# A change to a kernel

A Trainium2 kernel in raw Bass. Each change is traced through the code before it is run; then its result is given, and at the end why.

## The inputs

From the reference program:

~~~python
D_MODEL = 1024
BATCH = 1
SEQ = 128
DEPTH = 2
DEC_BATCH = 1
DEC_SEQ = 128
PAST_LEN = 128
GRID_W = 64
EPS = 1e-6
MIN_GATE = 1e-30
ROPE_BASE = 10000.0
Q_BLOCK = 128
H_DA = 8
DA_QK = 32
DA_V = 64
H_RET = 4
RET_DK = 64
RET_DV = 64
RET_CHUNK = 64
H_HG = 4
HG_DK = 64
HG_DV = 64
HG_CHUNK = 16
D_DA_QK = H_DA * 2 * DA_QK
D_DA_V = H_DA * DA_V
D_RET_QK = H_RET * RET_DK
D_RET_V = H_RET * RET_DV
D_HG_K = H_HG * HG_DK
D_HG_V = H_HG * HG_DV
IN_SPLITS = (D_DA_QK, D_DA_QK, D_DA_V,
             D_RET_QK, D_RET_QK, D_RET_V, D_RET_V,
             D_HG_K, D_HG_K, D_HG_K, D_HG_V, D_HG_V)
D_IN = 2 * D_DA_QK + D_DA_V + 2 * D_RET_QK + 2 * D_RET_V + 3 * D_HG_K + 2 * D_HG_V
D_MIX = D_DA_V + D_RET_V + D_HG_V
N_EXPERTS = 16
N_GROUPS = 4
EXPERTS_PER_GROUP = 4
TOP_K = 2
D_EXPERT = 512
MASKED_SCORE = -2.0
kernel_name = "hybrid_diffusion_prefix_step"
~~~

The reference program's inputs, by name, type and shape:

~~~text
x_prompt: float32 [1, 128, 1024]
x_sample: float32 [1, 128, 1024]
cache_k: float32 [1, 2, 128, 8, 2, 32]
cache_v: float32 [1, 2, 128, 8, 64]
state_ret: float32 [1, 2, 2, 4, 64, 64]
state_hgrn: float32 [1, 2, 2, 4, 64, 64]
c: float32 [1, 1024]
c_ctx: float32 [1024]
w_in: float32 [2, 1024, 3840]
w_out: float32 [2, 1024, 1024]
w_ada: float32 [2, 1024, 6144]
b_ada: float32 [2, 6144]
norm_mix: float32 [2, 1024]
norm_ffn: float32 [2, 1024]
da_qnorm: float32 [2, 32]
da_knorm: float32 [2, 32]
da_lambda: float32 [2, 4, 32]
da_subln: float32 [2, 64]
ret_decay: float32 [2, 2, 4]
ret_norm: float32 [2, 64]
hg_lb: float32 [2, 256]
hg_norm: float32 [2, 64]
w_router: float32 [1024, 16]
router_bias: float32 [16]
w_gate: float32 [2, 16, 1024, 512]
w_up: float32 [2, 16, 1024, 512]
w_down: float32 [2, 16, 512, 1024]
~~~

## The kernel

This version passes the check below. Parts that the changes do not touch are left out, as marked.

~~~python
import itertools
import math
from contextlib import ExitStack
import numpy as np
import concourse.bass as bass
from concourse import mybir
from concourse.alu_op_type import AluOpType as ALU
P = 128
D = 1024
KC = D // P
L = 2
NG = 2
D_IN = 3840
NH, DQ, DV = 8, 32, 64
HR, DR = 4, 64
NE, DE = 16, 512
KE = DE // P
SLOTS = 64
# ... lines 19 to 21 left out
RING = 8
N_SLOTS = 14
HOME = {"eP": 8, "wT": 9, "qc": 10, "ra": 11, "kd": 12, "late": 13}
# ... lines 25 to 29 left out
KH = KC // 2
BLK = 512
# ... lines 32 to 43 left out
def host_constants():
# ... lines 45 to 68 left out
    c["slot"] = np.tile(np.arange(SLOTS)[None], (P, 1))
# ... lines 70 to 75 left out
class Ledger:
# ... lines 77 to 88 left out
    def value(self, sem, where, n, cum, turn):
# ... lines 90 to 96 left out
        if t("T0"):
            rounds = turn if where[0] == "T" else cum[l + (where[0] == "A")]
# ... lines 99 to 102 left out
class Counts:
# ... lines 104 to 106 left out
        self.last = None
# ... lines 108 to 116 left out
    def before(self, sem, l=None):
        return self.value(sem, f"L{self.l if l is None else l}", 0)
    def of(self, *label, l=None):
        return self.sem(self.find(label, l)[0])
    def at(self, *label, l=None):
        return self.value(*self.find(label, l))
    def makes(self, *label):
        self.last = (label[0], *self.led.made(label[0], label))
        return self.sem(label[0])
    def last_value(self):
        return self.value(*self.last)
    def claim(self, b):
        where, n = self.led.made(f"bank{b}_claim")
        t = self.led.totals
        for w in SECTIONS:
            t[(f"bank{b}_free", w)] = t.get((f"bank{b}_full", w), 0)
        return self.value(f"bank{b}_free", where, n - 1)
    def fills(self, b, *label):
        self.led.made(f"bank{b}_full", label)
        return self.sem(f"bank{b}_full")
    def freed(self, read, *label):
        sem, where, n = self.find(read)
        sem = sem.replace("_full", "_free")
        if label:
            self.led.found[((where, self.led.turn) if where[0] == "T" else where, *label)] = (sem, where, n)
        self.last = (sem, where, n)
        return self.sem(sem)
    def bank(self, *read):
        return int(self.find(read)[0][4])
# ... lines 146 to 151 left out
def build(nc, io, known, final=False):
# ... lines 153 to 159 left out
    with ExitStack() as ctx:
        sems = {}
        def S(name):
            if name not in sems:
                sems[name] = ctx.enter_context(nc.semaphore(name))
            return sems[name]
        def sb(name, *shape):
            return ctx.enter_context(nc.sbuf_tensor(name, [P, *shape], f32))
        ps = ctx.enter_context(nc.psum_tensor("ps", [P, 8, BLK], f32))
# ... lines 169 to 172 left out
        hnT = sb("hnT", KC, NG * P)
        modX, modG = sb("modX", BLK), sb("modG", BLK)
        modTs = sb("modT", L, 4, KC, NG)
        C = {}
# ... lines 177 to 182 left out
        condT, silT, sile = sb("condT", NG, KC), sb("silT", KC, 32), sb("sile", NG, KC)
# ... lines 184 to 188 left out
        nrmTs = part(mods, 0, L * 2 * KC).rearrange("p (l a k) -> p l a k", l=L, a=2)
        badaTs = part(mods, L * 2 * KC, L * 4 * KC).rearrange("p (l a k) -> p l a k", l=L, a=4)
# ... lines 191 to 200 left out
        wrt, rbias = C["wrt"].rearrange("p (k e) -> p k e", k=KC), C["rbias"]
# ... lines 202 to 208 left out
        sq, late = sb("sq", D), sb("late", 4 * BLK + 64)
        t1, nsq = part(late, 0, D), part(late, D, BLK)
        rt = part(late, 3 * BLK, 14 * NG * NE).rearrange("p (i g e) -> p i g e", i=14, g=NG)
        stat = part(late, 4 * BLK - 64, NG * 64).rearrange("p (g n) -> p g n", g=NG)
        xy = sb("xy", 2, HR, NG * P)
        X, Y = xy[:, 0], xy[:, 1]
        fa = sb("fa", 2 * HR * NG * P)
        F = fa[:, 0:HR * NG * P].rearrange("p (h t) -> p h t", h=HR)
        A = fa[:, HR * NG * P:2 * HR * NG * P].rearrange("p (g h t) -> p g h t", g=NG, h=HR)
# ... lines 218 to 227 left out
        gt, seatno = sb("gt", NG, NE), sb("seatno", NG, NE)
        need = sb("need", 8)
# ... lines 230 to 240 left out
        seat, seatG, picked_token, seatT1 = (by_group(pf[:, 4 * D + i * NG * P:4 * D + (i + 1) * NG * P]) for i in range(4))
# ... lines 242 to 249 left out
        zeros = zero[:].bitcast(mybir.dt.bfloat16)
        def flat_slot(s):
            if s < RING:
                return ring[:, s].rearrange("p k n -> p (k n)")
            return (eP[:, 1], wT[:].rearrange("p a n -> p (a n)"), home_qc[:], home_ra[:], home_kd[:], late[:, 0:4 * BLK])[s - RING]
        kept = {"e0": eP[:, 0], "e1": eP[:, 1], "wT": flat_slot(HOME["wT"]), "kc": home_kc[:], "es": home_es[:],
                "hn": hnT[:].rearrange("p k t -> p (k t)"), "xy": xy[:].rearrange("p a h t -> p (a h t)"), "fa": fa[:]}
        def by_k(s, n):
            return flat_slot(s)[:, 0:KH * n].rearrange("p (k n) -> p k n", n=n)
        def tok(g):
            return slice(g * P, (g + 1) * P)
# ... lines 261 to 268 left out
        def passes(g):
            return (0,) if g == 0 else (0, 1)
        def eslot(g, p):
            return 0 if g == 0 else 1 - p
        gates_out = ap["gates"]
# ... lines 274 to 280 stand in the diff
        block = ctx.enter_context(nc.Block())
        def one(i):
            return slice(i, i + 1)
        def count_of_rounds(e, i):
            e.sem_inc(S("rounds_seen"), 1)
            return e.value_load(roundsi[0:1, one(i)], min_val=0, max_val=4 * L)
        @block.sync
        def _(sp):
# ... lines 289 to 291 left out
            for s in range(N_SLOTS):
                sp.sem_inc(c.makes(f"slot{s}_used"), 1)
            def load(dst_cols, src, s=None):
                if s is None:
                    s = n_loads[0] % RING
                    n_loads[0] += 1
                where, n = led.made(f"slot{s}_load")
                t = led.totals
                for w in SECTIONS:
                    t[(f"slot{s}_used", w)] = t.get((f"slot{s}_load", w), 0)
                sp.wait_ge(S(f"slot{s}_used"), c.value(f"slot{s}_used", where, n - 1))
                sp.dma_start(dst_cols(s), src).then_inc(S(f"slot{s}_loaded"), 16)
            def load_ada(l, what, k):
                wide = lambda s: ring[:, s:s + 1].rearrange("p o k n -> p o (k n)").rearrange("p o (v n) -> p o v n", v=2)
                a, b = ADA[what]
                load(wide, w_ada[:, one(l), k, a:b + 1:b - a])
            for l in range(L):
# ... lines 309 to 312 left out
                def first_loads(*labels, slots):
                    for label in labels:
                        sp.wait_ge(c.of(*label), c.at(*label))
                        sp.sem_inc(S("homes_seen"), 1)
                    led.where = f"T{l}"
                    for s in slots:
                        if s in FIRST_OF_TURN:
                            load(flat_slot, experts[FIRST_OF_TURN.index(s), 0], s)
                            led.made(f"slot{s}_load", n=TURNS // 2 - 1)
                        else:
                            load(flat_slot, experts[0, TURN_ORDER[l].index(s)], s)
                            led.made(f"slot{s}_load", n=TURNS - 1)
                    led.where = f"L{l}"
                def keep(home, *labels):
                    for label in labels:
# ... lines 328 to 336 stand in the diff
                        sp.wait_ge(S(f"{home}_spent"), c.cum[l])
# ... lines 338 to 343 stand in the diff
                    if l and name == "f":
                        for step in IN_CHANGE:
                            load_ada(*step)
                    for step in itertools.islice(steps, behind):
                        load_ada(*step)
                keep("fa", ("hkd",))
                for step in steps:
# ... lines 351 to 356 left out
                first_loads(slots=TURN_ORDER[l][1:5])
                keep("e0", ("wPT", 1, 1, 1))
                keep("wT", ("dao", 1, 1))
                first_loads(("ro", 1), slots=(HOME["ra"], HOME["kd"]))
                first_loads(slots=TURN_ORDER[l][7:9])
                keep("xy", ("x1", 1))
# ... lines 363 to 370 stand in the diff
                def turn_load(s, at, nth, uses):
                    sp.wait_ge(S(f"slot{s}_used"), led.value(f"slot{s}_used", f"T{l}", 0, c.cum, 0) + uses)
                    sp.dma_start(flat_slot(s), experts[nth, at].rearrange("i p m -> p (i m)")).then_inc(S(f"slot{s}_loaded"), 16)
                pairs = TURNS // 2
                with sp.Fori(pairs * c.cum[l] if l else 0, until) as q:
                    odd = sp.snap(q % pairs * 2 + 1)
                    even = sp.snap((q + 1) % pairs * 2)
# ... lines 378 to 383 left out
                    sp.wait_ge(S("blocks"), l + 2)
# ... lines 385 to 391 left out
        def _(pe):
            c = Counts(led, S)
            led.where = "start"
            n_slots, n_tr, owed = [0], [0], []
            def mm(*a, **k):
                ins = nc.tensor.matmul(*a, **k)
                return ins
            def pay(ins):
                if owed:
                    s = owed.pop(0)
                    ins.then_inc(S(f"{s}_spent" if s in KEPT else f"slot{s}_used"), 1)
                return ins
            def slot(s=None):
                if s is None:
                    s = n_slots[0] % RING
                    n_slots[0] += 1
                pe.wait_ge(S(f"slot{s}_loaded"), c.loads(s))
                return s
            def sweep(out, lhs, rhs, n, free_group=False):
                for k in range(n):
                    last = mm(out, lhs(k), rhs(k), start=(k == 0), stop=(k == n - 1), skip_group_check=free_group)
                    if k < n - 1:
                        pay(last)
                return last
            def step_pattern(i, d):
                return C["tri"][:, (2 * i + d) * P:(2 * i + d + 1) * P]
            def bank_of_transposes(label, sources, b=None):
# ... lines 419 to 421 left out
                pe.wait_ge(S(f"bank{b}_free"), c.claim(b))
                for i, src in enumerate(sources):
                    last = nc.tensor.transpose(ps[:, b, i * P:(i + 1) * P], src, C["ident"][:])
# ... lines 425 to 432 left out
            def stream_zeros(b, n):
                for _ in range(n):
                    mm(ps[:, b, :], zeros[:, 0:P], zeros[:, 0:BLK], start=True, stop=True, skip_group_check=True)
            def claim_for_norm():
                b = (0, 3)[n_tr[0] % 2]
                n_tr[0] += 1
                pe.wait_ge(S(f"bank{b}_free"), c.claim(b))
                return b
            def normalized_group(stage, factors, g, ahead=None, first=None):
                xv = xs[:, g].rearrange("p (k q) -> p k q", k=KC)
                for h in range(2):
# ... lines 444 to 448 left out
                        last = nc.tensor.transpose(ps[:, b, k * P:(k + 1) * P], xv[:, KH * h + k, :], C["ident"][:])
                        if k < KH - 1:
                            pay(last)
                    last.then_inc(c.fills(b, stage + "T", g, h), 1)
            def copied_group(stage, g):
                for h in range(2):
                    pe.wait_ge(c.of(stage + "S", g, h), c.at(stage + "S", g, h))
            for b in range(8):
                pe.sem_inc(c.makes(f"bank{b}_free"), 1)
            pe.wait_ge(c.of("silT"), c.at("silT"))
            ada_done = [0, 0]
            def ada_step(l, what, k):
                b = 1
                if k == 0:
                    pe.wait_ge(S(f"bank{b}_free"), c.claim(b))
                s = slot()
                cols = ring[:, s].rearrange("p k n -> p (k n)")
                for j in range(4):
                    last = mm(ps[32 * j:32 * j + 32, b, :], silT[:, k, :], cols[:, j * BLK:(j + 1) * BLK], start=(k == 0), stop=(k == KC - 1))
                    if not (k == KC - 1 and j == 3):
                        pay(last)
                owed.append(s)
                if k == KC - 1:
                    last.then_inc(c.fills(b, "ada", l, what), 1)
# ... lines 473 to 477 left out
            for l in range(L):
# ... lines 479 to 481 left out
                def modulation_by_feature(l, norm, b=0):
                    pe.wait_ge(c.of("modX", l, norm), c.at("modX", l, norm))
                    pe.wait_ge(S(f"bank{b}_free"), c.claim(b))
                    for k in range(KH):
                        last = nc.tensor.transpose(ps[:, b, k * P:(k + 1) * P], modX[:, k * P:(k + 1) * P], C["ident"][:])
                        if k < KH - 1:
                            pay(last)
                    last.then_inc(c.fills(b, "modT", l, norm), 1)
# ... lines 490 to 506 stand in the diff
                    label = ("hn1S", g, half) if l else (f"hn1S{g}", half)
                    pe.wait_ge(c.of(*label), c.at(*label))
                turn_of_banks = itertools.cycle((2, 3, 0))
                def next_bank():
                    b = next(turn_of_banks)
                    pe.wait_ge(S(f"bank{b}_free"), c.claim(b))
                    return b
                def by_head(name, p, ss):
                    b = next_bank()
                    for hl in range(2):
                        h = 2 * p + hl
                        for k in range(KC):
                            for d in range(2):
                                col = 64 * h + 256 * d
                                last = mm(ps[64 * d:64 * d + 64, b, 256 * hl:256 * (hl + 1)], by_k(ss[k // KH], 512)[:, k % KH, col:col + 64], hnT[:, k, :], start=(k == 0), stop=(k == KC - 1), skip_group_check=True)
                                if not (hl and k == KC - 1 and d):
                                    pay(last)
                    last.then_inc(c.fills(b, "projP", name, p), 1)
                    if p:
                        owed.extend(ss)
                def by_head_and_group(name, p, ss, b):
                    for g in range(NG):
                        if l and g:
                            normalized_group("hn1", "xn1", 1)
                        for hl in range(2):
                            h = 2 * p + hl
                            for k in range(KC):
                                if not hl and not k % KH:
                                    wait_for_input(g, k // KH)
                                for d in range(2):
                                    col = 64 * h + 256 * d
                                    last = mm(ps[64 * d:64 * d + 64, b, 256 * hl + P * g:256 * hl + P * (g + 1)], by_k(ss[k // KH], 512)[:, k % KH, col:col + 64], hnT[:, k, tok(g)], start=(k == 0), stop=(k == KC - 1), skip_group_check=True)
                                    if not (g and hl and k == KC - 1 and d):
                                        pay(last)
                    last.then_inc(c.fills(b, "projP", name, p), 1)
                def queries_by_head_pair(ss):
# ... lines 543 to 548 left out
                    last.then_inc(c.fills(b, "projP", "q"), 1)
                    owed.extend(ss)
                def by_head_pair(a, hp, ss, b=None):
                    b = next_bank() if b is None else b
                    for k in range(KC):
                        col = 256 * a + P * hp
# ... lines 555 to 622 left out
                def da_scores(g, p):
# ... lines 624 to 630 left out
                    for mi in range(nm):
                        m = p * nm + mi
                        for j in range(4):
# ... lines 634 to 636 left out
                            if mi == nm - 1:
                                last.then_inc(c.fills(4 + j, "score", g, p, j), 1)
# ... lines 639 to 644 left out
                def da_values(g, p):
# ... lines 646 to 656 left out
                    last.then_inc(c.fills(b, "dao", g, p), 1)
                def ret_scores(g):
                    for hl in range(2):
                        pe.wait_ge(S(f"bank{4 + 2 * g + hl}_free"), c.claim(4 + 2 * g + hl))
                    pe.wait_ge(c.of("projS", "r", 0), c.at("projS", "r", 0))
                    pe.wait_ge(c.of("projS", "r", 1), c.at("projS", "r", 1))
                    for hp in range(2):
                        for hl in range(2):
                            q = slice(64 * hl, 64 * hl + 64)
                            last = mm(ps[:, 4 + 2 * g + hl, hp * P:(hp + 1) * P], rkT[q, hp, tok(g)], rqT[q, hp, tok(g)], start=True, stop=True)
                            if hp:
                                last.then_inc(c.fills(4 + 2 * g + hl, "rS", g, hl), 1)
                def ret_values(g):
# ... lines 670 to 674 left out
                    for h in range(HR):
                        to = ps[:, b, h * DR:(h + 1) * DR]
                        last = mm(to, rA[:, g, h, :], proj[:, g, T_RV + h * DR:T_RV + (h + 1) * DR], start=True, stop=not g)
                        if g:
                            for d in range(2):
                                last = mm(to, rqi[:, d, h // 2, :], s0r[:, d, h, :], start=False, stop=(d == 1))
                    last.then_inc(c.fills(b, "ro", g), 1)
                blocks = {}
                def open_block(name):
                    blocks[name] = [slot(RING), slot(RING + 1)] if name == "f" else [slot(), slot()]
# ... lines 685 to 696 stand in the diff
                ada_behind("q")
                ss = open_block("a")
                b = by_token("a", 0, 0, ss)
                by_token("a", 0, 1, ss, b)
                b = by_token("a", 1, 0, ss)
# ... lines 702 to 770 left out
                def out_of(n, g):
                    ss = out_slots[n // 2]
                    b = 4 + 2 * (n % 2) + g
                    pe.wait_ge(S(f"bank{b}_free"), c.claim(b))
                    last = sweep(ps[:, b, 0:256], lambda k: hnT[:, k, tok(g)], lambda k: by_k(ss[k // KH], BLK)[:, k % KH, 256 * (n % 2):256 * (n % 2 + 1)], KC)
                    last.then_inc(c.fills(b, "out", n, g), 1)
# ... lines 777 to 787 left out
                copied_group("mix", 1)
                out_of(0, 1)
                out_of(1, 1)
                normalized_group("hn2", "xn2", 0)
                end_state(1, "h", T_GI)
# ... lines 793 to 800 stand in the diff
                for b in range(4, 8):
                    pe.wait_ge(S(f"bank{b}_free"), c.claim(b))
                    mm(ps[:, b, :], zeros[:, 0:P], zeros[:, 0:BLK], start=True, stop=False, skip_group_check=True)
                scores(1).then_inc(c.fills(2, "router"), 1)
                def row_bank(g, h):
                    bank_of_transposes(("rows", g, h), [hnT[:, 4 * h + k, g * P:(g + 1) * P] for k in range(4)])
# ... lines 807 to 811 left out
                pe.wait_ge(S("bank2_free"), c.claim(2))
# ... lines 813 to 819 left out
                last.then_inc(c.fills(2, "ahead"), 1)
# ... lines 821 to 823 left out
                pe.wait_ge(S("bank0_free"), c.claim(0))
                stream_zeros(0, 5)
                mm(ps[:, 0, :], zeros[:, 0:P], zeros[:, 0:BLK], start=True, stop=True).then_inc(c.fills(0, "idle"), 1)
                mm(ps[:, 0, :], zeros[:, 0:P], zeros[:, 0:BLK], start=True, stop=True).then_inc(S("bank0_free"), 1)
                pe.wait_ge(S("rounds"), l + 2)
                c.cum[l + 1] = count_of_rounds(pe, l + 1)
                with pe.Fori(c.cum[l], c.cum[l + 1]) as r:
# ... lines 831 to 833 left out
                    def gather():
                        led.turn = 0
                        pe.wait_ge(c.of("seat", 0), c.at("seat", 0))
                        for half in range(2):
                            pe.wait_ge(S(f"bank{half}_free"), c.claim(half))
# ... lines 839 to 843 left out
                            last.then_inc(c.fills(half, "xT", half), 1)
# ... lines 845 to 934 left out
        def _(dve):
            c = Counts(led, S)
            led.where = "start"
            tt, ts, stt = v.tensor_tensor, v.tensor_scalar, v.scalar_tensor_tensor
            step = ["dve_step"]
            def st(ins, *label):
                ins.then_inc(c.makes(*(label or (step[0],))), 1)
                dve.wait_ge(S(c.last[0]), c.last_value())
            def red(out, in_, op=ALU.add):
                return v.tensor_reduce(out=out, in_=in_, axis=AX, op=op)
            def cols(a, g, n, h=HR):
# ... lines 946 to 948 left out
            st(v.tensor_copy(roundsi[:], roundsf[:]), "rounds")
# ... lines 950 to 960 left out
            for l in range(L):
                c.l = l
                led.where = f"L{l}"
                modT = modTs[:, l]
                def normed(stage, g):
                    dve.wait_ge(c.of(stage + "r", g), c.at(stage + "r", g))
                    for h in range(2):
                        half = slice(h * BLK, (h + 1) * BLK)
                        st(ts(xs[:, g, half], x[:, g, half], stat[:, g, 2:3], None, ALU.mult), stage, g, h)
                def modulation_by_feature(l, norm):
                    dve.wait_ge(c.of("modT", l, norm), c.at("modT", l, norm))
                    b = c.bank("modT", l, norm)
                    strips = ps[:, b].rearrange("p (k j r) -> p j k r", k=KH, j=4)
                    for a in range(2):
                        at = 2 * norm + a
                        ins = tt(modTs[:, l, at].rearrange("p (h k) g -> p h k g", h=2), strips[:, 2 * a:2 * a + 2, :, 0:NG],
                                 badaTs[:, l, at].rearrange("p (h k o) -> p h k o", h=2, o=1).broadcast_to([P, 2, KH, NG]), ALU.add)
                    ins.then_inc(c.freed(("modT", l, norm)), 1)
                    dve.wait_ge(S(c.last[0]), c.last_value())
                    st(stt(out=modTs[:, l, 2 * norm + 1], in0=modTs[:, l, 2 * norm + 1], scalar=1.0, in1=nrmTs[:, l, norm].rearrange("p (k o) -> p k o", o=1).broadcast_to([P, KC, NG]), op0=ALU.add, op1=ALU.mult), "modS", l, norm)
# ... lines 981 to 983 left out
                def shifted(stage, a, halves):
                    dve.wait_ge(c.of("modS", l, a, l=l - (a == 0)), c.at("modS", l, a, l=l - (a == 0)))
                    for g, h in halves:
                        dve.wait_ge(c.of(stage + "T", g, h), c.at(stage + "T", g, h))
                        b = c.bank(stage + "T", g, h)
                        for k in range(4):
                            kc = 4 * h + k
                            ins = ts(hnT[:, kc, tok(g)], ps[:, b, k * P:(k + 1) * P], modT[:, 2 * a + 1, kc, one(g)], modT[:, 2 * a, kc, one(g)], ALU.mult, ALU.add)
                        ins.then_inc(c.freed((stage + "T", g, h), stage + "S", g, h), 1)
                        dve.wait_ge(S(c.last[0]), c.last_value())
                if l == 0:
                    for h in range(2):
                        dve.wait_ge(c.of("hn1T", 0, h), c.at("hn1T", 0, h))
                        b = c.bank("hn1T", 0, h)
                        v.tensor_copy(hnT[:, KH * h:KH * (h + 1), 0:P], ps[:, b].rearrange("p (k t) -> p k t", k=KH)).then_inc(c.freed(("hn1T", 0, h)), 1)
                        dve.wait_ge(S(c.last[0]), c.last_value())
                    dve.wait_ge(c.of("mod_dma"), c.at("mod_dma"))
                    bound = t1[:, 0:HR]
# ... lines 1002 to 1012 stand in the diff
                    for l_ in range(L):
                        st(tt(lbin[:, l_], lbin[:, l_], t1[:, HR:2 * HR], ALU.mult))
                    st(tt(bound, lbin[:, 0], lbin[:, 1], ALU.add))
                    st(tt(lbt[:, 0], lbin[:, 0], lbin[:, 0], ALU.subtract))
                    st(tt(lbt[:, 1], bound, lbin[:, 0], ALU.subtract))
                    st(ts(oml[:].rearrange("p l h -> p (l h)"), lbt[:].rearrange("p l h -> p (l h)"), -1.0, 1.0, ALU.mult, ALU.add))
# ... lines 1019 to 1049 left out
                def gates(p):
                    E, R = e2[:, p], F[:, 2 * p:2 * p + 2, :].rearrange("p h t -> p (h t)")
                    dve.wait_ge(c.of("projP", "f", p), c.at("projP", "f", p))
                    b = c.bank("projP", "f", p)
                    ts(E, ps[:, b], -80.0, None, ALU.max).then_inc(c.freed(("projP", "f", p), "zc", p), 1)
                    dve.wait_ge(S(c.last[0]), c.last_value())
# ... lines 1056 to 1067 left out
                def queries():
                    E = e2[:, 0]
# ... lines 1070 to 1073 left out
                    for to, at in ((Y, 0), (X, 64)):
                        for hl in range(2):
                            q = slice(64 * hl, 64 * hl + 64)
                            ins = tt(to[at:at + 64].rearrange("p (hp hl) t -> p hl hp t", hl=2)[:, hl], dhd(ps[q, b]), dhd(E[q]), ALU.mult)
# ... lines 1078 to 1095 left out
                    v.tensor_copy(proj[:, g, T_OF[name]:T_OF[name] + BLK], ps[:, b]).then_inc(c.freed(("projP", name, g), "projS", name, g), 1)
# ... lines 1097 to 1128 left out
                def merged(g):
                    dve.wait_ge(c.of("hY", g, NLV), c.at("hY", g, NLV))
                    first, second = (Y, X) if g else (X, Y)
# ... lines 1132 to 1140 left out
                def normed_maps(g):
                    both = both_of(g)
# ... lines 1143 to 1147 left out
                def rotated_maps(g):
                    both = both_of(g)
# ... lines 1150 to 1158 left out
                def group_norm(read, n, w, g, at, base):
# ... lines 1160 to 1168 left out
                    ins = tt(out, out, w[:].rearrange("p (o d) -> p o d", o=1).broadcast_to([P, n, 64]), ALU.mult)
                    return ins, out
                def da_norm(g, p, *label):
                    n = 8 // (1 + g)
                    ins, _ = group_norm(("dao", g, p), n, subln, g, 16 + 4 * p, 256 * p)
                    st(ins, *label)
                def gated_norm(name, w, g, at, base, col, *label):
                    ins, out = group_norm((name, g), HR, w, g, at, base)
# ... lines 1177 to 1191 left out
                def differences(g, p):
# ... lines 1193 to 1199 left out
                    for hd in range(n // 2):
                        i0 = 2 * hd
                        first, second = (eP[:, s, i * nk * P:(i + 1) * nk * P] for i in (i0, i0 + 1))
# ... lines 1203 to 1279 left out
                def first_residual(n, g):
# ... lines 1281 to 1283 left out
                    tt(t1[:, 0:256], ps[:, 4 + 2 * (n % 2) + g, 0:256], gbuf1[:, g, sl], ALU.mult).then_inc(c.freed(("out", n, g)), 1)
                    dve.wait_ge(S(c.last[0]), c.last_value())
# ... lines 1286 to 1323 left out
                first_best(rt[:, 9], "rank16", NE, rt[:, 10], rt[:, 11])
                st(stt(out=rt[:, 9], in0=rt[:, 10], scalar=-1e30, in1=rt[:, 9], op0=ALU.mult, op1=ALU.add))
                first_best(rt[:, 9], "rank16", NE, rt[:, 12], rt[:, 11])
                st(tt(rt[:, 13], rt[:, 10], rt[:, 12], ALU.add), "picks", 0)
                st(tt(rt[:, 10], rt[:, 13], sc, ALU.mult))
                st(red(stat[:, 0, 0:NG], rt[:, 10]))
                st(v.reciprocal(stat[:, 0, 2:4], stat[:, 0, 0:NG]))
# ... lines 1331 to 1343 stand in the diff
                        first = seatno[:, g, 0:2].rearrange("p (e o) -> p e o", o=1).broadcast_to([P, 2, SLOTS])
                        st(tt(seat[:, g].rearrange("p (e s) -> p e s", e=2), C["slot"][:].rearrange("p (o s) -> p o s", o=1).broadcast_to([P, 2, SLOTS]), first, ALU.is_equal), "seat", g - 1)
                def gated_seats(t, to, *label):
                    for g in range(NG):
                        for e in range(2):
# ... lines 1349 to 1357 left out
                with dve.Fori(c.cum[l], c.cum[l + 1]) as r:
# ... lines 1359 to 1371 left out
                    both = ps[:, c.bank("seatT")]
# ... lines 1373 to 1376 left out
                    v.tensor_copy(seatT[1], by_group(both[:, NG * P:2 * NG * P])).then_inc(c.freed(("seatT",), "seatTs"), 1)
                    dve.wait_ge(S(c.last[0]), c.last_value())
                    for t in range(TURNS):
# ... lines 1380 to 1383 left out
                        if t == TURNS - 1:
                            ts(seatno[:], seatno[:], -float(SLOTS), None, ALU.add).then_inc(S("later_seats"), 1)
# ... lines 1386 to 1390 left out
                        tt(gs, ps[:, 2], ge, ALU.mult).then_inc(c.freed(("gu", 0)), 1)
                        dve.wait_ge(S(c.last[0]), c.last_value())
                        dve.wait_ge(c.of("gu", 1), c.at("gu", 1))
                        tt(act, ps[:, 3], gs, ALU.mult).then_inc(c.freed(("gu", 1), "act"), 1)
                        dve.wait_ge(S(c.last[0]), c.last_value())
# ... lines 1396 to 1416 left out
        def _(acte):
            c = Counts(led, S)
            led.where = "start"
            def st(ins, *label):
                ins.then_inc(c.makes(*(label or (step[0],))), 1)
                acte.wait_ge(S(c.last[0]), c.last_value())
            act_ = nc.scalar.activation
            step = ["act_step"]
# ... lines 1425 to 1430 left out
            def evac(read, out, *label, fn=None):
                acte.wait_ge(c.of(*read), c.at(*read))
                b = c.bank(*read)
                src = ps[:, b]
                (nc.scalar.copy(out, src) if fn is None else fn(src)).then_inc(c.freed(read, *label), 1)
                acte.wait_ge(S(c.last[0]), c.last_value())
            nc.scalar.preload_act_table_set("natural_log_exp_and_others")
            for name in ("stored", "mixed", "x2"):
                acte.sem_inc(c.makes(name), 1)
# ... lines 1440 to 1444 left out
            for l in range(L):
                c.l = l
                led.where = f"L{l}"
                modT = modTs[:, l]
# ... lines 1449 to 1471 left out
                def modulation(l, what, norm):
                    if l and not norm:
                        acte.wait_ge(c.of("modT", 0, 1), c.at("modT", 0, 1))
                    evac(("ada", l, what), modX[:], "modX", l, norm)
                def shifted(stage, a):
                    acte.wait_ge(c.of("modS", l, a, l=l - (a == 0)), c.at("modS", l, a, l=l - (a == 0)))
                    for h in (1,):
                        acte.wait_ge(c.of(stage + "T", 1, h), c.at(stage + "T", 1, h))
                        b = c.bank(stage + "T", 1, h)
                        for k in range(4):
                            kc = 4 * h + k
                            ins = act_(hnT[:, kc, P:2 * P], ps[:, b, k * P:(k + 1) * P], AF.Identity, bias=modT[:, 2 * a, kc, 1:2], scale=modT[:, 2 * a + 1, kc, 1:2])
                        ins.then_inc(c.freed((stage + "T", 1, h), stage + "S", 1, h), 1)
                        acte.wait_ge(S(c.last[0]), c.last_value())
# ... lines 1486 to 1497 stand in the diff
                    led.found[(led.where, "lbe")] = led.found[(led.where, "lbe", L - 1)]
                else:
                    shifted("hn1", 0)
                def gate_rows(l):
                    if l:
                        acte.wait_ge(c.of("gates_out", l=0), c.at("gates_out", l=0))
                    evac(("ada", l, "g"), modG[:], "gate_rows", l)
# ... lines 1505 to 1546 left out
                def exponentials(g, p):
# ... lines 1548 to 1550 left out
                    for j in range(4):
                        for mi in range(nm):
                            i = mi * 4 + j
                            ins = ex_(eP[:, s, i * nk * P:(i + 1) * nk * P], ps[:, 4 + j, mi * nk * P:(mi + 1) * nk * P], DQ ** -0.5, bias=neg[:, i:i + 1], accum_out=sums[:, i:i + 1])
# ... lines 1555 to 1656 left out
        def _(pool):
# ... lines 1658 to 1710 left out
            for l in range(L):
# ... lines 1712 to 1723 left out
                if not l:
                    pool.wait_ge(c.of("projP", "f", 0), c.at("projP", "f", 0))
                    pool.dma_start(C["later"][:], ap["later"]).then_inc(S("later_dma"), 16)
# ... lines 1727 to 1734 left out
                pool.sem_inc(c.makes("hT", 0), 1)
# ... lines 1736 to 1751 left out
                for a in range(2):
                    for h in range(2):
                        row = 32 * (2 * a + h)
                        pool.dma_start(modG[row:row + NG, :], ap["b_ada"][one(l), (2 + 3 * a) * D + h * BLK:(2 + 3 * a) * D + (h + 1) * BLK].broadcast_to([NG, BLK]), accum_op=ALU.add).then_inc(S("bias"), 16)
                led.made("bias", ("bias",), 64)
                pool.wait_ge(c.of("bias"), c.at("bias"))
# ... lines 1758 to 1763 left out
                for g in range(NG):
                    pool.wait_ge(c.of("hM", g), c.at("hM", g))
                    pool.sem_inc(S("homes_free"), 1)
                gate_rows(l, 0, gbuf1, "gate1")
# ... lines 1768 to 1774 stand in the diff
    bada = np.asarray(inputs["b_ada"]).reshape(L, 6, KC, P)
    lb = np.asarray(inputs["hg_lb"]).reshape(L, HR, DR).transpose(2, 0, 1)
    packs = {"begin": ("ident",)}
    packs["later"] = tuple(n for n in consts if n not in packs["begin"])
    out = {"cond": np.concatenate([by_part(inputs["c_ctx"]), by_part(inputs["c"])], 1)}
    out["mods"] = np.concatenate([np.stack([feature(inputs["norm_mix"]), feature(inputs["norm_ffn"])], 2).reshape(P, -1),
                                  bada[:, (0, 1, 3, 4)].transpose(3, 0, 1, 2).reshape(P, -1),
# ... lines 1782 to 1788 left out
    ret = np.asarray(inputs["state_ret"])[0].reshape(L, 2, HR // 2, 2, DR, DR)
    out["s0r"] = ret.transpose(0, 3, 4, 1, 2, 5).reshape(L, P, 2, HR // 2, DR)
    return {n: np.ascontiguousarray(a, dtype=np.float32) for n, a in out.items()}, packs
def laid_out(inputs):
    halves = lambda a, k: a.reshape(*a.shape[:-2], 2, k, P, a.shape[-1]).swapaxes(-3, -2)
    w_in = np.asarray(inputs["w_in"])
# ... lines 1795 to 1800 stand in the diff
_OUTS = [("o_yp", (1, P, D)), ("o_ys", (1, P, D)), ("o_k", (1, L, P, NH, 2, DQ)), ("o_v", (1, L, P, NH, DV)),
         ("o_ret", (1, L, 2, HR, DR, DR)), ("o_hg", (1, L, 2, HR, DR, DR))]
def kernel(**inputs):
    import concourse.bacc as bacc
    from concourse.bass_utils import run_bass_kernel_spmd
    weights = laid_out(inputs)
# ... lines 1807 to 1827 left out
~~~

## The check

Each version is built for the chip and then run in the instruction-level simulator with its race detector on. The run must end, and the outputs must be finite and agree with the reference within bounds. A version can fail by a data race, a semaphore race, a deadlock, NaN or inf, wrong values, a read of memory that it has not written, or a refusal by the build. The simulator fills memory that was never written with NaN and refuses most reads of bytes that still belong to an earlier tile. The race detector takes semaphore waits and drains, with what follows from them, as order. Queue order serves between TensorE's matmuls and transposes, except in the row-tile case below; on another engine it does not order a compute instruction's write after an earlier compute instruction's read, whatever the distance. It also counts as data races, when nothing orders them, two engines on one PSUM bank and 32-partition quadrant, reads included; two matmuls from different row tiles of one tiling mode into one bank and quadrant; and two Pool instructions in which different Q7 cores both read or both write the same 16 partitions, the cores being counted from each operand's start partition. A wait on an engine's compute instruction covers its earlier compute instructions. Most reads of SBUF or PSUM bytes last written under another tensor's name are refused, padding included.

## Change 1, to the kernel above

~~~diff
--- before.py
+++ after.py
@@ -274,7 +274,6 @@
         rows_out = [ap[f"token_rows{l}"] for l in range(L)]
         w_ada = ap["w_ada"].rearrange("l (p k) (v n) -> p l k v n", k=KC, n=D)
         ADA = {"x": (0, 1), "g": (2, 5), "y": (3, 4)}
-        EARLY = [(0, "x", k) for k in range(KC)]
         IN_CHANGE = [(1, "g", k) for k in range(AT_CHANGE)]
         LATER = [[(0, "g", k) for k in range(KC)] + [(0, "y", k) for k in range(KC)] + [(1, "x", k) for k in range(KC)],
                  [(1, "g", k) for k in range(AT_CHANGE, KC)] + [(1, "y", k) for k in range(KC)]]
@@ -328,9 +327,8 @@
                         sp.wait_ge(c.of(*label), c.at(*label))
                         sp.sem_inc(S("homes_seen"), 1)
                     sp.dma_start(kept[home], experts[KEPT.index(home), TURN_LOADS - 1]).then_inc(S(f"{home}_kept"), 16)
-                if l == 0:
-                    for step in EARLY:
-                        load_ada(*step)
+                def load_early(half, i):
+                    load(flat_slot, ap["w_early"][KC // 2 * half + i])
                 steps = iter(LATER[l])
                 if l:
                     for home in ("wT", "e1"):
@@ -338,6 +336,9 @@
                         sp.sem_inc(S("homes_seen"), 1)
                 for (name, col, n), behind in zip(IN_BLOCKS, ADA_BEHIND[l]):
                     for r in range(2):
+                        if not l and name == "f":
+                            for i in range(KC // 2):
+                                load_early(r, i)
                         size = P * KH * n
                         at = D * IN_AT[name] + r * size
                         load(lambda s: flat_slot(s)[:, 0:KH * n], ap["w_in"][l, at:at + size].rearrange("(p m) -> p m", p=P), RING + r if name == "f" else None)
@@ -363,8 +364,7 @@
                 first_loads(slots=TURN_ORDER[l][9:])
                 keep("kc", ("hstate",))
                 keep("hn", ("rows", 1, 1))
-                sp.wait_ge(S("rounds"), l + 2)
-                first_loads(slots=(HOME["late"],))
+                first_loads(("seat", 0), slots=(HOME["late"],))
                 keep("es", ("mixed", 0), ("mixed", 1), ("stored",), ("stored_state",))
                 led.where = f"T{l}"
                 until = sp.alloc_register(f"pairs_until{l}")
@@ -490,17 +490,37 @@
                 def at_change(b):
                     for step in IN_CHANGE:
                         ada_step(*step)
+                def early_step(half, i):
+                    b = (1, 5)[half]
+                    if not i:
+                        pe.wait_ge(S(f"bank{b}_free"), c.claim(b))
+                    s = slot()
+                    cols = flat_slot(s)
+                    for j in range(4):
+                        last = mm(ps[32 * j:32 * j + 32, b, :], silT[:, 2 * i + j // 2, :], cols[:, j * BLK:(j + 1) * BLK], start=(i == 0), stop=(i == KC // 2 - 1))
+                        if not (i == KC // 2 - 1 and j == 3):
+                            pay(last)
+                    owed.append(s)
+                    if i == KC // 2 - 1:
+                        last.then_inc(c.fills(b, "early", half), 1)
+                def early_modulation(half):
+                    b = (1, 5)[half]
+                    pe.wait_ge(c.of("modX", 0, 0, half), c.at("modX", 0, 0, half))
+                    pe.wait_ge(S(f"bank{b}_free"), c.claim(b))
+                    for k in range(KH):
+                        last = nc.tensor.transpose(ps[:, b, k * P:(k + 1) * P], modX[:, k * P:(k + 1) * P], C["ident"][:])
+                        if k < KH - 1:
+                            pay(last)
+                    last.then_inc(c.fills(b, "modT", 0, 0, half), 1)
                 if l == 0:
                     b = claim_for_norm()
-                    for step in EARLY[0:5]:
-                        ada_step(*step)
+                    for i in range(KC // 2):
+                        early_step(0, i)
                         stream_zeros(b, 3)
                     pe.wait_ge(c.of("begin_dma"), c.at("begin_dma"))
                     normalized_group("hn1", "xn1", 0, first=b)
                     normalized_group("hn1", "xn1", 1)
-                    for step in EARLY[5:]:
-                        ada_step(*step)
-                    modulation_by_feature(0, 0)
+                    early_modulation(0)
                 else:
                     normalized_group("hn1", "xn1", 0, at_change)
                 def wait_for_input(g, half):
@@ -685,12 +705,39 @@
                     return blocks[name]
                 def ada_behind(name):
                     ada_steps(ADA_BEHIND[l]["fqabirvs".index(name)])
+                def first_block(half, s, banks):
+                    for p in range(2):
+                        for hl in range(2):
+                            h = 2 * p + hl
+                            for g in range(NG):
+                                if not p and not hl:
+                                    wait_for_input(g, half)
+                                for k in range(KH):
+                                    for d in range(2):
+                                        col = 64 * h + 256 * d
+                                        last = mm(ps[64 * d:64 * d + 64, banks[p], 256 * hl + P * g:256 * hl + P * (g + 1)], by_k(s, 512)[:, k, col:col + 64], hnT[:, KH * half + k, tok(g)], start=False, stop=(half == 1 and k == KH - 1), skip_group_check=True)
+                                        if not (half and hl and g and k == KH - 1 and d):
+                                            pay(last)
+                            if not half and h < 2:
+                                early_step(1, 2 * h)
+                                early_step(1, 2 * h + 1)
+                            elif not half and h == 2:
+                                early_modulation(1)
+                        if half:
+                            last.then_inc(c.fills(banks[p], "projP", "f", p), 1)
+                    owed.append(s)
                 b = next_bank()
                 if not l:
-                    stream_zeros(b, 5)
-                ss = open_block("f")
-                by_head_and_group("f", 0, ss, b)
-                by_head("f", 1, ss)
+                    banks = (b, next_bank())
+                    stream_zeros(b, 2)
+                    for b in banks:
+                        mm(ps[:, b, :], zeros[:, 0:P], zeros[:, 0:BLK], start=True, stop=False, skip_group_check=True)
+                    first_block(0, slot(RING), banks)
+                    first_block(1, slot(RING + 1), banks)
+                else:
+                    ss = open_block("f")
+                    by_head_and_group("f", 0, ss, b)
+                    by_head("f", 1, ss)
                 ada_behind("f")
                 ss = open_block("q")
                 queries_by_head_pair(ss)
@@ -793,8 +840,13 @@
                 out_of(2, 1)
                 out_of(3, 1)
                 def scores(g):
-                    copied_group("hn2", g)
-                    return sweep(ps[:, 2, g * NE:(g + 1) * NE], lambda k: hnT[:, k, tok(g)], lambda k: wrt[:, k, :], KC)
+                    for k in range(KC):
+                        if k % KH == 0:
+                            pe.wait_ge(c.of("hn2S", g, k // KH), c.at("hn2S", g, k // KH))
+                        last = mm(ps[:, 2, g * NE:(g + 1) * NE], hnT[:, k, tok(g)], wrt[:, k, :], start=(k == 0), stop=(k == KC - 1))
+                        if k < KC - 1:
+                            pay(last)
+                    return last
                 pe.wait_ge(S("bank2_free"), c.claim(2))
                 scores(0)
                 normalized_group("hn2", "xn2", 1, lambda b: stream_zeros(b, 9))
@@ -1002,11 +1054,18 @@
                     st(tt(bound, lbin[:, 0], lbin[:, 1], ALU.max))
                     for l_ in range(L):
                         st(tt(lbt[:, l_], lbin[:, l_], bound, ALU.subtract), "lbd", l_)
-                    modulation_by_feature(0, 0)
-                    for k in range(KC):
-                        ins = ts(hnT[:, k, 0:P], hnT[:, k, 0:P], modT[:, 1, k, 0:1], modT[:, 0, k, 0:1], ALU.mult, ALU.add)
-                        if k % KH == KH - 1:
-                            ins.then_inc(c.makes("hn1S0", k // KH), 1)
+                    for half in range(2):
+                        dve.wait_ge(c.of("modT", 0, 0, half), c.at("modT", 0, 0, half))
+                        strips = ps[:, c.bank("modT", 0, 0, half)].rearrange("p (k j r) -> p j k r", k=KH, j=4)
+                        hk = slice(KH * half, KH * (half + 1))
+                        both = modTs[:, 0, 0:2, hk]
+                        st(tt(both, strips[:, 0:2, :, 0:NG], badaTs[:, 0, 0:2, hk].rearrange("p a (k o) -> p a k o", o=1).broadcast_to([P, 2, KH, NG]), ALU.add))
+                        tt(both, both, strips[:, 2:4, :, 0:NG], ALU.add).then_inc(c.freed(("modT", 0, 0, half)), 1)
+                        dve.wait_ge(S(c.last[0]), c.last_value())
+                        st(stt(out=modTs[:, 0, 1, hk], in0=modTs[:, 0, 1, hk], scalar=1.0, in1=nrmTs[:, 0, 0, hk].rearrange("p (k o) -> p k o", o=1).broadcast_to([P, KH, NG]), op0=ALU.add, op1=ALU.mult), "modS", 0, 0, half)
+                        for k in range(KH * half, KH * (half + 1)):
+                            ins = ts(hnT[:, k, 0:P], hnT[:, k, 0:P], modT[:, 1, k, 0:1], modT[:, 0, k, 0:1], ALU.mult, ALU.add)
+                        ins.then_inc(c.makes("hn1S0", half), 1)
                     dve.wait_ge(c.of("lbe"), c.at("lbe"))
                     st(tt(bound, lbin[:, 0], lbin[:, 1], ALU.add))
                     st(v.reciprocal(t1[:, HR:2 * HR], bound))
@@ -1331,13 +1390,13 @@
                 st(tt(gt[:], rt[:, 10], stat[:, 0, 2:4].rearrange("p (g o) -> p g o", o=1).broadcast_to([P, NG, NE]), ALU.mult))
                 st(ts(rt[:, 9], rt[:, 13], -FAR, FAR, ALU.mult, ALU.add))
                 dve.wait_ge(c.of("ahead"), c.at("ahead"))
-                st(tt(seatno[:], rt[:, 9], ps[:, 2, 0:NG * NE].rearrange("p (g e) -> p g e", g=NG), ALU.add))
-                red(need[:, 0:1], ps[:, 2, 2 * NE:3 * NE], ALU.max).then_inc(c.freed(("ahead",)), 1)
-                dve.wait_ge(S(c.last[0]), c.last_value())
+                st(red(need[:, 0:1], ps[:, 2, 2 * NE:3 * NE], ALU.max))
                 n_over = NG * P // SLOTS
                 st(tt(need[:, 1:1 + n_over], C["over"][:], need[:, 0:1].broadcast_to([P, n_over]), ALU.is_lt))
                 st(red(need[:, 6:7], need[:, 1:1 + n_over]))
                 st(tt(roundsi[:, one(l + 1)], need[:, 6:7], roundsf[:, one(l)], ALU.add), "rounds")
+                tt(seatno[:], rt[:, 9], ps[:, 2, 0:NG * NE].rearrange("p (g e) -> p g e", g=NG), ALU.add).then_inc(c.freed(("ahead",)), 1)
+                dve.wait_ge(S(c.last[0]), c.last_value())
                 modulation_later = l + 1 < L
                 def seats():
                     for g in range(NG):
@@ -1486,12 +1545,14 @@
                 if l == 0:
                     for h in range(2):
                         evac(("hn1T", 1, h), None, fn=lambda src: nc.scalar.copy(hnT[:, KH * h:KH * (h + 1), P:2 * P], src.rearrange("p (k t) -> p k t", k=KH)))
-                    modulation(0, "x", 0)
-                    acte.wait_ge(c.of("modS", 0, 0), c.at("modS", 0, 0))
-                    for k in range(KC):
-                        ins = act_(hnT[:, k, P:2 * P], hnT[:, k, P:2 * P], AF.Identity, bias=modT[:, 0, k, 1:2], scale=modT[:, 1, k, 1:2])
-                        if k % KH == KH - 1:
-                            ins.then_inc(c.makes("hn1S1", k // KH), 1)
+                    for half in range(2):
+                        if half:
+                            acte.wait_ge(c.of("modT", 0, 0, 0), c.at("modT", 0, 0, 0))
+                        evac(("early", half), modX[:], "modX", 0, 0, half)
+                        acte.wait_ge(c.of("modS", 0, 0, half), c.at("modS", 0, 0, half))
+                        for k in range(KH * half, KH * (half + 1)):
+                            ins = act_(hnT[:, k, P:2 * P], hnT[:, k, P:2 * P], AF.Identity, bias=modT[:, 0, k, 1:2], scale=modT[:, 1, k, 1:2])
+                        ins.then_inc(c.makes("hn1S1", half), 1)
                     acte.wait_ge(c.of("lbd", L - 1), c.at("lbd", L - 1))
                     for l_ in range(L):
                         st(ex_(lbin[:, l_], lbt[:, l_]), "lbe", l_)
@@ -1768,7 +1829,7 @@
             rows_of_turns(L - 1)
             second_residual(L - 1)
     return dict(led.count), dict(led.found)
-_INS = ["x_prompt", "x_sample", "w_in", "w_out", "w_ada", "b_ada", "w_experts"]
+_INS = ["x_prompt", "x_sample", "w_in", "w_out", "w_ada", "w_early", "b_ada", "w_experts"]
 def packed(inputs, consts):
     by_part = lambda a: np.asarray(a).reshape(P, -1)
     feature = lambda a: np.asarray(a).reshape(L, KC, P).transpose(2, 0, 1)
@@ -1795,6 +1856,8 @@
     out = {"w_in": np.concatenate([halves(w_in[:, :, col:col + n], KH).reshape(L, -1) for _, col, n in IN_BLOCKS], 1)}
     w_out = np.asarray(inputs["w_out"]).reshape(L, D, 2, BLK).transpose(0, 2, 1, 3)
     out["w_out"] = halves(w_out, KH).reshape(L, 2, 2, P, KH * BLK)
+    first = np.asarray(inputs["w_ada"])[0].reshape(P, KC // 2, 2, 6, 2, BLK)[:, :, :, 0:2]
+    out["w_early"] = first.transpose(4, 1, 0, 2, 3, 5).reshape(KC, P, 4 * BLK)
     by_turn = lambda n, k: halves(np.asarray(inputs[n]), k).reshape(L, TURNS, 2, 2, P, 4 * BLK).swapaxes(2, 3)
     out["w_experts"] = np.stack([by_turn("w_gate", KH), by_turn("w_up", KH), by_turn("w_down", KE // 2)], 2).reshape(L, TURNS * TURN_LOADS, P, 4 * BLK)
     return {n: np.ascontiguousarray(a, dtype=np.float32) for n, a in out.items()}
~~~

### Trace

1. The hunks in order.
 - `EARLY` goes.
 - SP: `load_early` sends `w_early` blocks into ring slots, four before each half of block "f" in layer 0.
 - SP: the "late" load (slot 13) waits on `("seat", 0)` instead of `rounds`.
 - PE: `early_step` and `early_modulation` on banks 1 and 5, with `silT` and `modX`.
 - PE: `first_block` over two banks, opened by zero matmuls.
 - PE: `scores` waits per half of `hnT`.
 - DVE: layer-0 modulation by halves, through `modTs`, `hnT` and `hn1S0`.
 - DVE: `seatno` moves after `rounds`; the `ahead` bank is freed later.
 - ACT: `modX` is filled twice, and `hn1S1` is made by halves.
 - Host: `w_early` in `_INS` and `laid_out`.

2. Do the SP and PE ring orders agree? SP in layer 0 at name "f": r=0 gives four early loads (ring slots 0 to 3), then w_in to slot 8; r=1 gives slots 4 to 7, then slot 9. PE takes `early_step(0, 0..3)` on 0 to 3, `slot(RING)` = 8, then inside half 0 `early_step(1, 0..3)` on 4 to 7, then `slot(RING + 1)` = 9. The next ring load on both sides is number 8, slot 0. The sequences match.

3. Are slots paid back once each, after their last reader? `owed.append(s)` follows a slot's fourth matmul, and the next paying matmul carries the increment. Slot 3 is paid in `normalized_group`'s transposes, slot 7 by the next `first_block` matmul, slot 8 by the first matmul of half 1, slot 9 by later work. In half 1 the last matmul of each p does not pay and carries `projP`. The Trainium skill on TensorE states that matmuls complete in program order, so a later matmul's increment covers the earlier reads. Closed.

4. Layout of `w_early`. Row `p*8 + 2i + kk` matches `"l (p k)"`. After `transpose(4, 1, 0, 2, 3, 5)`, block `4*half + i` holds for partition p the strips (kk, v), j = 2kk + v. PE uses `silT[:, 2 * i + j // 2, :]`, hence kk = j//2 and v = j%2. For i=3, j=3: chunk 7, scale. Strips 0 and 1 hold shift and scale over even chunks, 2 and 3 over odd ones. The DVE adds `strips[:, 0:2]` plus bias, then `strips[:, 2:4]`. Column k*128+q of half h is feature chunk 4h+k, matching `hk`. Shapes are [P,2,4,2] throughout, with one PSUM input per instruction. The values come out right.

5. Accumulation in banks 1 and 5: each j writes its own quadrant with `start=(i == 0)`, so one start cannot clear another's bits, since the clear is per bank and written quadrant. All 128 rows are written before ACT copies the bank. Closed.

6. Does `modX` suffer a write during a read? ACT fills half 0 from bank 1; PE transposes it after `("modX", 0, 0, 0)`; ACT's half 1 first does `acte.wait_ge(c.of("modT", 0, 0, 0), ...)`, so the old readers are finished. The later fill for `("ada", 0, "y")` waits on a PE matmul issued after `early_modulation(1)`; that wait covers the earlier transposes. Ordered.

7. Bank counts. Bank 1: claim, fill by early, free by ACT; claim, fill by modT, free by DVE on the second `tt`. The first `tt` is waited through `st`. Bank 5 does the same and is claimed before any score use. One free follows each fill, and ACT's free precedes PE's second claim, which precedes DVE's free. No two increments compete.

8. Could the half-by-half chain lock? PE: early 0, hn1T for both groups, `early_modulation(0)`; ACT has copied `hn1T` of group 1 before `early` 0, which was already issued. DVE forms modS half 0 and `hn1S0` half 0; ACT forms `hn1S1` half 0. PE then runs `first_block(0)`: h=0 waits on these, early steps 0 and 1, h=1, steps 2 and 3, h=2, then `early_modulation(1)`. ACT meanwhile stands at `early` half 1 and fills `modX`. DVE then forms half 1, and `first_block(1)` proceeds. SP's slot 9 load waits only on its own turn. No cycle.

9. `first_block` in PSUM: `next_bank()` gives banks 2 and 3; bank 3 waits for ACT's last `hn1T` copy. The full-bank zero matmul with `start=True` sets the bits on all partitions and columns; all projections use `start=False`. For p=1, hl=1, g=1 the columns are 384 to 511. Both halves add eight k in total. The d halves are column tiles with K=128, so no row tile differs. `stream_zeros(b, 2)` lands before the opening zeros. Values hold.

10. `hnT` by halves: PE reads chunks 0 to 3 while DVE and ACT alter 4 to 7. The first half-1 matmuls call `wait_for_input(g, 1)` for g=0 and g=1, both inside p=0, hl=0; all later reads follow on PE. DVE's scalars come after its `st` waits. Closed.

11. `scores`: k=0 waits on half 0, k=4 on half 1, for each g. All eight chunks are covered; group 1's second half comes from ACT under the same `hn2S` label. Closed.

12. `seatno` and the late slot. `late[:, 0:2048]` contains `rt` (1536 to 1983) and the first 64 columns of `stat`. `seatno` reads `rt[:, 9]` after `rounds`, so a load released by `rounds` would overwrite it. SP now waits on `("seat", 0)`, made for g=1 after `seatno` and its wait. That also puts `rounds` ahead of SP's later loop. PE's bank 2 claim waits for `freed(("ahead",))`, now on `seatno`, the last reader.

13. Is `("seat", 0)` findable from SP in section `L{l}`? The call of `seats()` and the body of `find` are left out, as are any waits on `homes_seen`, which gains one increment per layer. The printed lines show `seats()` defined before the round loop with turn-0 experts `0:2`. This cannot be settled further.

14. Forecast: no printed line yields a fault. The riskiest new access is the late-slot load over `rt`, closed by the `("seat", 0)` wait; next is the second fill of `modX`, closed by the `modT` wait. The residual doubt is the unseen label lookup. The version should pass.

Verdict before the run: it passes the check (chance of passing: 77 in 100).

### Result

The version passed the check.

## Why change 1 passed

A near version failed with a data race:

~~~text
RaceCondition: Single-core race (core 0)
WRITE(late) without proper synchronization with prior op READ(late) which is DVE instruction #318, but this WRITE is only synchronized with DVE instructions through #317. The current op is SDMA packets on HWDGE queue of SP (qSPDynamicHW) engines 0,1,2,3,4,5,6,7,8,9,10,11,12,13,14,15 (#70 on engine 0).
Prior Instruction I-5749 : DVE TensorTensor wait:S[rounds]>=2 out=[dt.float32@seatno_set:[[32, 128], [1, 32]]] in=[dt.float32@late_set+1824:[[2112, 128], [1, 32]], dt.float32@ps_set+1024:[[4096, 128], [1, 32]]] op=AluOpType.add  update:S[bank2_free]++1
[cut]
~~~

From that version to this one:

~~~diff
--- before.py
+++ after.py
@@ -365,6 +365,5 @@
                 keep("kc", ("hstate",))
                 keep("hn", ("rows", 1, 1))
-                sp.wait_ge(S("rounds"), l + 2)
-                first_loads(slots=(HOME["late"],))
+                first_loads(("seat", 0), slots=(HOME["late"],))
                 keep("es", ("mixed", 0), ("mixed", 1), ("stored",), ("stored_state",))
                 led.where = f"T{l}"
~~~

The change's weakest point is slot 13. `flat_slot` gives it `late[:, 0:4 * BLK]`, columns 0 to 2047, while `rt` occupies `late` columns 1536 to 1983. The DVE hunk moves the `seatno` add, which reads `rt[:, 9]` at 1536 + 9·32 = 1824, behind the instruction that makes `rounds`.

In the kernel before the change, `seatno` and its wait stood ahead of that instruction. SP's `sp.wait_ge(S("rounds"), l + 2)` therefore covered the read.

The near version kept that SP wait. Its message names the pair: a DMA on SP's queue writes `late`, and a DVE add reads `late_set+1824`, outputs `seatno` and increments `bank2_free`. The write was ordered with DVE only through #317; the read is #318.

The two versions differ only in this wait and in the `homes_seen` increment that `first_loads` makes after it. `first_loads(("seat", 0), slots=(HOME["late"],))` waits on a label made in `seats()` after `seatno` has been waited for and used. The check's rule decides: a wait on an engine's compute instruction covers that engine's earlier compute instructions, not later ones. The overwrite is real in kind for a chip too, since no wait holds the DMA back until that read is done, but a chip was not run.

The trace in hindsight. The forecast was right. Step 12 decided it: it placed `rt` (1536 to 1983) inside `late[:, 0:2048]`, saw that a load released by `rounds` would overwrite what `seatno` reads, and closed it with the `("seat", 0)` wait. The near version's message confirms that pair at column 1824. Step 13 rested on left-out lines, the body of `find` and the call of `seats()`; the pass settles that the label resolves and that the added `homes_seen` increment does no harm in the simulator. Step 3 relied partly on the left-out start of the transposes in `normalized_group`.

To carry over. When an instruction is moved past the increment that another queue uses as its release, list every buffer the moved instruction still reads and check that the releasing wait now names an instruction at or after it, above all where a DMA target aliases scratch such as `rt` in `late`.
